# A change to a kernel

A Trainium2 kernel in raw Bass. Each change is traced through the code before it is run; then its result is given, and at the end why.

## The inputs

From the reference program:

~~~python
D_MODEL = 1024
BATCH = 1
SEQ = 256
DEPTH = 2
N_A_LAYERS = (DEPTH + 1) // 2
N_B_LAYERS = DEPTH // 2
DIFF_HEAD_DIM = 64
DIFF_V_DIM = 2 * DIFF_HEAD_DIM
DIFF_HEADS = D_MODEL // DIFF_V_DIM
MOBA_HEAD_DIM = 64
MOBA_HEADS = D_MODEL // MOBA_HEAD_DIM
MOBA_BLOCK = 256
MOBA_TOPK = 3
D_FF = 4 * D_MODEL
REL_BUCKETS = 32
REL_MAX_DIST = 128
REL_HEADS = 2 * DIFF_HEADS
Q_BLOCK = 128
DEEPNORM_ALPHA = (2 * DEPTH) ** 0.25
DEEPNORM_BETA = (8 * DEPTH) ** -0.25
LN_EPS = 1e-5
DEPTH_2 = 1
EPS = 1e-6
NEG_INF = -1e30
FORCE_SCORE = 1e9
ROPE_THETA = 500000.0
A_HEADS = 8
A_KV_HEADS = 2
A_HEAD_DIM = 64
A_ROPE_DIM = A_HEAD_DIM // 4
CMP_LEN = 32
CMP_STRIDE = 16
CMP_HIDDEN = 256
SLC_LEN = 64
SLC_TOPK = 16
WINDOW = 512
A_WIDTH = A_HEADS * A_HEAD_DIM
A_KV_WIDTH = A_KV_HEADS * A_HEAD_DIM
B_HEADS = 8
Q_LORA = 256
KV_LORA = 128
B_NOPE = 64
B_ROPE = 32
B_V = 64
B_QK = B_NOPE + B_ROPE
B_WIDTH = B_HEADS * B_V
MIX_WIDTH = A_WIDTH + B_WIDTH
IN_WIDTH = sum(IN_SIZES)
P_HEADS = 8
def setup_inputs(seed=0):
    out = dict(first_inputs(seed))
    for name, value in second_inputs(seed + 1).items():
        if name != "x":
            out[name + "_2"] = value
    return out
def setup_inputs(seed=0):
    import zlib
    import numpy as np
    out = dict(_drawn_inputs(seed))
    spreads = {}
    factors = {'lam_a': 8.0,
     'subln_a': 8.0,
     'norm1_gain_2': 3.508,
     'nsa_q_gain_2': 8.0,
     'nsa_kc_gain_2': 8.0,
     'nsa_ks_gain_2': 8.0,
     'nsa_kw_gain_2': 8.0,
     'mla_q_lora_gain_2': 8.0,
     'mla_kv_lora_gain_2': 6.851,
     'mla_q_gain_2': 8.0,
     'mla_k_gain_2': 8.0,
     'out_gain_a_2': 5.706,
     'out_gain_b_2': 5.029,
     'norm2_gain_2': 8.0,
     'peer_w_q_2': 5.319,
     'peer_sub_keys_2': 5.234,
     'peer_u_2': 5.833,
     'peer_v_2': 5.228}
    for name, (base, spread) in spreads.items():
        noise = np.random.default_rng([zlib.crc32(name.encode()), seed]).standard_normal(out[name].shape)
        drawn = base * np.exp(spread * noise) if base else spread * noise
        out[name] = __import__('jax').numpy.asarray(drawn.astype(out[name].dtype))
    for name, factor in factors.items():
        out[name] = (out[name] * factor).astype(out[name].dtype)
    return out
~~~

## The kernel

This version passes the check below. Parts that the changes do not touch are left out, as marked.

~~~python
from contextlib import ExitStack, contextmanager
import math
import numpy as np
import concourse.bass as bass
from concourse import mybir
F32 = mybir.dt.float32
F32R = mybir.dt.float32r
U32 = mybir.dt.uint32
I32 = mybir.dt.int32
ALU = mybir.AluOpType
ACT = mybir.ActivationFunctionType
X = mybir.AxisListType.X
P = 128
D = 1024
S = 256
NT = S // P
NB = D // P
# ... lines 18 to 65 left out
    count = np.broadcast_to(np.arange(TOPK), (P, TOPK))
# ... lines 67 to 73 left out
        self.engine = engine
# ... lines 75 to 77 left out
    def take(self, name, n=1):
        self.skip(name, n)
        return self.seen[name] if self.trip is None else self.trip * self.per[name] + self.seen[name]
    @contextmanager
    def loop(self, trips, **per):
        before = dict(self.seen)
# ... lines 84 to 91 left out
def spread(ap, *dims):
    return bass.AP(ap.tensor, ap.offset, [list(ap.ap[0])] + [list(d) for d in dims])
# ... lines 94 to 97 left out
def build(nc, T, out):
    with ExitStack() as ctx:
        sems = {}
        def sem(name):
            if name not in sems:
                sems[name] = ctx.enter_context(nc.semaphore(name))
            return sems[name]
# ... lines 105 to 151 left out
        hT = sb("hT", [P, NB, S])
# ... lines 153 to 214 left out
        gain1_turned, gain2_turned, query_eps = piece(8), piece(8), piece(2)
# ... lines 216 to 237 left out
        hT_first = relu[:, :, :].rearrange("p a n -> p (a n)").rearrange("p (c s) -> p c s", c=NB)
# ... lines 239 to 259 left out
        ps = [ctx.enter_context(nc.psum_tensor(f"ps{i}", [P, HALF], F32)) for i in range(8)]
# ... lines 261 to 377 left out
        def _(pe):
# ... lines 379 to 387 left out
            def turn_pair(j, bank):
                for cc in range(2):
                    for t in range(NT):
                        last = pe.transpose(ps[bank][:, cc * S + t * P:cc * S + t * P + P],
                                            nat[:, t, (2 * j + cc) * P:(2 * j + cc + 1) * P], ident)
                last.then_inc(sem("turned_s"), 1)
            def turn_over(src, ready=None, split=False, then_wait=None):
                for t in range(NT):
                    if then_wait and t:
                        landed(then_wait)
                    for c in range(NB):
# ... lines 399 to 404 left out
                        if t == NT - 1 and c % 2:
                            last.then_inc(sem("turned_s" if split else "turned_v" if c < 4 else "turned_a"), 1)
            def keep_turning(bank, n):
                for _ in range(n):
                    pe.transpose(ps[bank][:, 0:P], ident, ident)
            def hT_ready():
                pe.wait_ge(sem("hT_v"), count.take("hT_v", 2))
# ... lines 412 to 484 left out
            def scores(q, k, banks, rows_of=lambda m: slice(64 * m, 64 * m + 64)):
                for m in range(2):
                    pe.matmul(ps[banks[m]][:, 0:P], q(m)[:, 0:P], k(m)[:, 0:P], start=True, stop=True)
                for m in range(2):
                    pe.matmul(ps[banks[m]][:, P:384], q(m)[:, P:S], k(m)[:, 0:S], start=True, stop=True)\
# ... lines 490 to 629 left out
                pe.sem_inc(sem("w1_used"), 1)
                pe.sem_inc(sem("mlp_done"), 1)
            def mlp():
                up(0, first=True, pair=3)
                up(1)
                down(0, first=True)
                up(0)
                down(1)
                up(1)
                with count.loop((N_CHUNK - 4) // 2, w0_split=4, w1_split=4, act_ready=2):
                    down(0)
                    up(0)
                    down(1)
                    up(1)
                last_downs()
            def key_queries(half):
                if half == 0:
                    landed(f"ring{PEER_SLOT}")
                w = ring[:, PEER_SLOT, :].rearrange("p (c n) -> p c n", n=256)
                for c in range(NB):
                    last = pe.matmul(ps[4 + half][:, 0:S], w[:, c, half * P:(half + 1) * P], hT[:, c, :],
                                     start=(c == 0), stop=(c == NB - 1))
                last.then_inc(sem("peer_q_done"), 1)
            def key_scores(j):
                pe.wait_ge(sem("pq_ready"), count.take("pq_ready", 4))
                pe.sem_inc(sem(f"ring{PEER_SLOT}_used"), 1)
                for t in range(NT):
                    for half in range(2):
                        last = pe.matmul(ps[7][:, t:t + 1], pq_sq[:, half * S + t * P:half * S + t * P + P], ones,
                                         start=(half == 0), stop=(half == 1))
                last.then_inc(sem("peer_sq_done"), 1)
                for t in range(NT):
                    for half in range(2):
                        last = pe.matmul(ps[6][:, (2 * t + half) * P:(2 * t + half + 1) * P],
                                         pq[:, half * S + t * P:half * S + t * P + P],
                                         keysT[:, bass.ds(j * (2 * P) + half * P, P)], start=True, stop=True)
                last.then_inc(sem("key_scores_done"), 1)
            def add_experts(t, ks, final=False):
                for k in ks:
                    pe.wait_ge(sem("diag_ready"), count.take("diag_ready"))
                    for n in range(2):
                        last = pe.matmul(ps[2 * t + n][:, :], diag[:, k % N_DIAG, :],
                                         slots[k][:, D + n * HALF:D + (n + 1) * HALF],
                                         start=False, stop=(final and k == TOPK - 1), skip_group_check=True)
                        if final and t == 1 and k == TOPK - 1 and n == 0:
                            last.then_inc(sem("v_used"), 1)
                    last.then_inc(sem("v_used"), 1)
            def unit(t, head=None, final=False):
                if head is None:
                    add_experts(t, range(TOPK), final)
                    return
                key_queries(0)
                add_experts(t, range(2))
                key_queries(1)
                add_experts(t, range(2, 6))
# ... lines 685 to 699 stand in the diff
                    for c in range(NB):
                        last = pe.matmul(ps[banks[half]][:, 0:P], w[:, c, half * P:(half + 1) * P], turned(c),
                                         start=(c == 0), stop=(c == NB - 1))
                    last.then_inc(sem("peer_q_done"), 1)
            def first_tile(half, t):
                return slice(half * S + t * P, half * S + t * P + P)
            def first_squares(t):
                for half in range(2):
                    last = pe.matmul(ps[7][:, t:t + 1], pq_sq[:, first_tile(half, t)], ones, start=(half == 0),
                                     stop=(half == 1))
                last.then_inc(sem("peer_sq_done"), 1)
            def first_scores(t):
                for half in range(2):
                    last = pe.matmul(ps[6][:, (2 * t + half) * P:(2 * t + half + 1) * P], pq[:, first_tile(half, t)],
                                     keysT_first[:, half * P:(half + 1) * P], start=True, stop=True)
                last.then_inc(sem("key_scores_done"), 1)
            def turn_out(n, bank):
                half, t = divmod(n, NT)
                pe.wait_ge(sem("nat_ready"), count.take("nat_ready"))
                for c in range(4):
                    last = pe.transpose(ps[bank][:, c * P:(c + 1) * P], nat[:, t, (4 * half + c) * P:(4 * half + c + 1) * P],
                                        ident)
                last.then_inc(sem("turned_s"), 1)
            def out_product(k, c):
                t = k // 2
                cut = slice((k % 2) * HALF, (k % 2 + 1) * HALF)
                last = product(ps[k][:, :], [x[:, c, t * P:(t + 1) * P] for x in (hT_high, hT_low)],
                               [x[c // 2][c % 2][:, cut] for x in (w_out_high, w_out_low)], start=(c == 0), stop=(c == NB - 1))
                if c == NB - 1:
                    last.then_inc(sem("acc_ready"), 1)
            def turn_keys(blocks, bank):
                for n, b in enumerate(blocks):
                    last = pe.transpose(ps[bank][:, n * P:(n + 1) * P], keys[:, b, :], ident)
                last.then_inc(sem("keys_turned"), 1)
            def out_and_first_choice():
                pe.wait_ge(sem("hT_split"), count.take("hT_split"))
                pe.wait_ge(sem("w0_split"), count.take("w0_split", 4))
                for c in range(4):
                    out_product(0, c)
                turn_out(2, 6)
                for c in range(4):
                    out_product(1, c)
                turn_out(3, 7)
                pe.wait_ge(sem("hT_split"), count.take("hT_split", 2))
                pe.wait_ge(sem("w0_split"), count.take("w0_split", 2))
                for k in range(2):
                    for c in (4, 5):
                        out_product(k, c)
                pe.wait_ge(sem("w1_split"), count.take("w1_split", 2))
                for k in range(2):
                    for c in (6, 7):
# ... lines 751 to 770 stand in the diff
                pe.wait_ge(sem("peer_set"), count.take("peer_set"))
                first_squares(0)
                for c in range(4, NB):
                    out_product(3, c)
# ... lines 775 to 781 stand in the diff
                pe.wait_ge(sem("key_scores_taken"), count.take("key_scores_taken"))
                first_squares(1)
                first_scores(1)
                pe.wait_ge(sem("keysT_ready"), count.take("keysT_ready", 5))
                for k in range(4):
                    pe.matmul(ps[k][:, :], zeros, hT[:, 0:2, :].rearrange("p c s -> p (c s)"), start=True, stop=False,
                              skip_group_check=True)
                unit(0, 1)
                unit(1)
                with count.loop(P_HEADS - 2, diag_ready=32, key_scores_taken=1, pq_ready=4, ring2_landed=16) as i:
                    unit(0, i + 2)
                    unit(1)
                unit(0, final=True)
                unit(1, final=True)
            def nsa_unit(branch, f):
                g = f // 2
                at = (C_VS, C_VW)[branch] + g * HD
                return (lambda m: hT[64 * m:64 * m + 64, f, :], lambda m: hT[64 * m:64 * m + 64, 4 + 2 * branch + g, :],
                        lambda m, t: proj[:, t, at:at + HD])
            def mla_unit(f):
                return (lambda m: mqT[:, 2 * f + m, :], lambda m: mkT[:, 2 * f + m, :],
                        lambda m, t: val[:, t, (2 * f + m) * HD:(2 * f + m + 1) * HD])
            def hybrid_attention():
                def in_product(c, k):
                    a = (k % 4) * HALF
                    z = min(a + HALF, C_END)
                    last = product(ps[k][:, 0:z - a], [x[:, c, (k // 4) * P:(k // 4) * P + P] for x in (hT_high, hT_low)],
                                   [x[:, a:z] for x in w_in_pairs[w_in_place[c]]], start=(c == 0), stop=(c == NB - 1))
                    if c == NB - 1:
                        last.then_inc(sem("v_side_done" if k < 4 else "a_side_done"), 1)
                    return last
                def take_in(c, half):
                    name = w_in_names[c]
                    pe.wait_ge(sem(name + "_split"), count.take(name + "_split"))
                    if half:
                        pe.sem_inc(sem(f"ring{c % 4}_used"), 1)
                turn_tile(h, 0)
                pe.wait_ge(sem("hT_split"), count.take("hT_split"))
                for c in range(3):
                    if c == 2:
                        turn_tile(h, 1)
                    for k in range(4):
                        if k % 2 == 0:
                            take_in(c, k // 2)
                        in_product(c, k)
                pe.wait_ge(sem("hT_split"), count.take("hT_split", 3))
                for c in range(NB):
                    for n, k in enumerate((4, 5, 6, 7) if c < 3 else (0, 1, 4, 5, 2, 3, 6, 7)):
                        if c >= 3 and n % 4 == 0:
                            take_in(c, n // 4)
                        last = in_product(c, k)
                    if c < 5:
                        last.then_inc(sem(w_in_names[c] + "_used"), 1)
                pe.wait_ge(sem("a_side_done"), count.take("a_side_done", 4))
                pe.sem_inc(sem("w1_used"), 1)
                pe.wait_ge(sem("proj_v"), count.take("proj_v", 4))
# ... lines 838 to 895 left out
                for c in range(NB):
# ... lines 897 to 903 left out
                    if c % 2:
                        last.then_inc(sem("turned_a"), 1)
# ... lines 906 to 911 left out
                for t in range(NT):
                    for f in range(4):
                        last = pe.matmul(ps[6][:, (4 * t + f) * 60:(4 * t + f + 1) * 60], hT[:, f, t * P:(t + 1) * P], kcT,
# ... lines 915 to 931 left out
                def turn_low_rank(n, bank):
                    if n < 2:
                        pe.wait_ge(sem("mqk_ready"), count.take("mqk_ready"))
                    for head in range(2):
                        for t in range(NT):
                            last = pe.transpose(ps[bank][0:QK, head * S + t * P:head * S + t * P + P],
# ... lines 938 to 975 left out
        def _(sc):
            count = Count(sc)
            def take_turned():
                for c in range(2, 4):
                    sc.wait_ge(sem("turned_a"), count.take("turned_a"))
                    sc.activation(hT[:, 2 * c:2 * c + 2, :], ps[4 + c][:, :].rearrange("p (c s) -> p c s", c=2), ACT.Copy)\
                        .then_inc(sem("hT_a"), 1)
            def take_tile(t):
                for c in range(2, 4):
                    sc.wait_ge(sem("turned_a"), count.take("turned_a"))
                    sc.activation(hT[:, 2 * c:2 * c + 2, t * P:(t + 1) * P],
# ... lines 987 to 1095 left out
                for k in range(2):
                    sc.wait_ge(sem("acc_ready"), count.take("acc_ready"))
                    sc.activation(val[:, 1, k * HALF:(k + 1) * HALF], ps[2 + k][:, :], ACT.Copy).then_inc(sem("val_a"), 1)
                take_projection(0, 0)
                qk_high(1, 0)
                take_projection(0, 1)
                qk_high(1, 1)
                with count.loop(3, sco_ready=8, proj_ready=4, probT_a_turned=2, qk0_landed=16, qk1_landed=16):
                    attend_block(0)
                    attend_block(1)
                exps(0)
                take_projection(1, 0)
                sc.wait_ge(sem("qk_split1"), count.take("qk_split1", 8))
                split_high(0, 1, halves=(0,))
                take_probT()
                split_high(0, 1, halves=(1,))
                take_projection(1, 1)
                exps(1)
                take_turned_high(reverse=True, pairs=(0, 1))
                split_high(1, 3, halves=(0,))
                take_probT()
                split_high(1, 3, halves=(1,))
            def final_split():
                sc.wait_ge(sem("raw3_landed"), count.take("raw3_landed", 16))
                for half in range(2):
                    sc.activation(final_high[half], ring[:, 3, half * D:(half + 1) * D], ACT.Copy).then_inc(sem("w_high"), 1)
            def out_and_mlp():
                take_turned_high(reverse=True, pairs=(2,))
                split_high(2, 2)
                take_turned_high(reverse=True, pairs=(3,))
                split_high(3, 1, "w1_used")
                split_high(0, 3, "w0_used")
                count.skip("acc_ready", 4)
                layer_norm()
                take_turned_high()
                split_high(2, 1, "w1_used")
                def step(b, more=True, first=False):
                    if first:
                        split_high(2 * b + 1, 0, "up_ready")
                    elif more:
                        split_high(2 - 2 * b, 1, "up_ready")
                    else:
                        final_split()
                        sc.wait_ge(sem("up_ready"), count.take("up_ready"))
                    sc.activation(relu[:, b, :], ps[4 + b][:, :], ACT.Relu).then_inc(sem("relu_ready"), 1)
                    sc.wait_ge(sem("relu_ready"), count.take("relu_ready"))
                    sc.activation(act_high[:, b, :], relu[:, b, :], ACT.Square).then_inc(sem("act_high"), 1)
                    if more and not first:
                        split_high(2 * b + 1, 0, "w0_used")
                step(0, first=True)
                grow_residual()
                with count.loop(N_CHUNK // 2 - 1, up_ready=2, relu_ready=2, w0_used=2, raw0_landed=16, raw1_landed=16,
                                raw2_landed=16, raw3_landed=16):
                    step(1)
                    step(0)
                step(1, more=False)
# ... lines 1152 to 1158 stand in the diff
            def first_queries(t, banks):
                for half in range(2):
                    sc.wait_ge(sem("peer_q_done"), count.take("peer_q_done"))
                    for dst, func in ((pq, ACT.Copy), (pq_sq, ACT.Square)):
                        sc.activation(dst[:, half * S + t * P:half * S + t * P + P], ps[banks[half]][:, 0:P], func)\
                            .then_inc(sem("pq_ready"), 1)
            def turned_high(n, bank):
                half, t = divmod(n, NT)
                sc.wait_ge(sem("turned_s"), count.take("turned_s"))
                sc.activation(hT_high[:, 4 * half:4 * half + 4, t * P:(t + 1) * P],
                              ps[bank][:, :].rearrange("p (c s) -> p c s", c=4), ACT.Copy).then_inc(sem("hT_high"), 1)
            def half_squares(n):
                half, t = divmod(n, NT)
                sc.wait_ge(sem("norm_due"), count.take("norm_due"))
                sc.activation(tmp[:, t, 0:HALF], nat[:, t, half * HALF:(half + 1) * HALF], ACT.Square,
                              accum_out=sq_sum[:, n:n + 1]).then_inc(sem("squares_summed"), 1)
            def out_and_first_choice():
                turned_high(0, 4)
                half_squares(2)
                turned_high(1, 5)
                half_squares(3)
                turned_high(2, 6)
                turned_high(3, 7)
                sc.wait_ge(sem("keys_turned"), count.take("keys_turned"))
                sc.activation(keysT_first, ps[4][:, 0:2 * P], ACT.Copy).then_inc(sem("keysT_ready"), 1)
                take_rows(0, 6)
                square_sum(0)
                first_queries(0, (0, 1))
                for n, bank in enumerate((4, 5, 0, 1)):
                    at = slice(2 * P + n * HALF, min(2 * P + (n + 1) * HALF, 2048))
                    sc.wait_ge(sem("keys_turned"), count.take("keys_turned"))
                    sc.activation(keysT[:, at], ps[bank][:, 0:at.stop - at.start], ACT.Copy).then_inc(sem("keysT_ready"), 1)
                square_sum(1)
                take_rows(1, 3)
                sc.activation(hT[:, :, 0:P], hT_first, ACT.Copy).then_inc(sem("keysT_ready"), 1)
                first_queries(1, (2, 3))
            def take_queries():
                for half in range(2):
                    sc.wait_ge(sem("peer_q_done"), count.take("peer_q_done"))
                    for dst, func in ((pq, ACT.Copy), (pq_sq, ACT.Square)):
                        sc.activation(dst[:, half * S:(half + 1) * S], ps[4 + half][:, 0:S], func)\
                            .then_inc(sem("pq_ready"), 1)
            def diagonals(t, ks, first=False):
                for k in ks:
                    if k >= N_DIAG or not first:
                        sc.wait_ge(sem("v_used"), count.take("v_used"))
                    sc.activation(diag[:, k % N_DIAG, :], ident, ACT.Copy, scale=weight[:, 16 * t + k:16 * t + k + 1])\
                        .then_inc(sem("diag_ready"), 1)
            def gates_of(t, scale=1.0):
                sc.wait_ge(sem("top_ready"), count.take("top_ready"))
                sc.activation(gate_w[:, 16 * t:16 * t + 16], top, ACT.Exp, bias=neg_top, scale=scale,
                              accum_out=mass[:, t:t + 1])\
                    .then_inc(sem("gate_w_ready"), 1)
            def gelu_of(a, z):
                sc.wait_ge(sem("dot_done"), count.take("dot_done", z - a))
                sc.activation(gelu[:, a:z], dots[:, a:z], ACT.Gelu_apprx_tanh).then_inc(sem("gelu_ready"), 1)
# ... lines 1215 to 1241 left out
            def hybrid_attention():
# ... lines 1243 to 1287 left out
                for c in range(4):
                    sc.wait_ge(sem("turned_a"), count.take("turned_a"))
                    if c < 2:
                        last = sc.activation(hT[:, 2 * c:2 * c + 2, :], ps[c][:, :].rearrange("p (c s) -> p c s", c=2),
                                             ACT.Copy)
                    else:
                        for half in range(2):
                            last = sc.activation(hT[half * HD:half * HD + HD, 2 * c:2 * c + 2, :],
# ... lines 1296 to 1306 left out
                def take_low_rank(n, bank):
                    sc.wait_ge(sem("m_turned_a"), count.take("m_turned_a"))
                    sc.activation((mqT, mkT)[n % 2][:, 2 * (n // 2):2 * (n // 2) + 2, :],
                                  ps[bank][0:QK, :].rearrange("p (h s) -> p h s", h=2), ACT.Copy).then_inc(sem("mT_a"), 1)
# ... lines 1311 to 1354 left out
        def _(po):
# ... lines 1356 to 1384 left out
            loads = [(pos_i[:, 0:2], bass.AP(pos.tensor, 0, [[1, P], [P, NT]])),
# ... lines 1386 to 1397 left out
                     (gain2_turned, T["norm2_gain_2"][0].rearrange("(c p) -> p c", p=P))]
# ... lines 1399 to 1476 left out
            po.sem_inc(sem("ring2_used"), 1)
            split_out(1, 3, "x_landed")
            po.wait_ge(sem("m_turned_a"), count.take("m_turned_a", 8))
            split_out(2, 0, "front_landed", half_rms)
            half_rms(2)
            half_rms(3)
            row_rms(0)
            def alone():
                po.sem_inc(sem("gathers_due"), 1)
            def gather(t, k):
                po.indirect_dma_start(slots[k], None, T["peer_uv"],
                                      bass.IndirectOffsetOnAxis(ap=expert[:, 16 * t + k:16 * t + k + 1], axis=0))\
                    .then_inc(sem(f"uv{k}_landed"), 16)
            def unit(t, power_at=None):
                po.wait_ge(sem("experts_ready"), count.take("experts_ready"))
                alone()
                for k in range(TOPK):
                    po.wait_ge(sem("v_used"), count.take("v_used"))
                    alone()
                    gather(t, k)
                    if k == power_at:
                        power(ms_out[:, 0:2], ms_in[:, 0:2], "ms_ready", "rms_ready")
            def first_unit():
                po.wait_ge(sem("experts_ready"), count.take("experts_ready"))
                alone()
                for k in range(4):
                    gather(0, k)
                power(ms_out[:, 0:1], ms_in[:, 0:1], "ms_ready", "rms_ready")
                row_rms(1)
                for k in range(4, 8):
                    gather(0, k)
                po.wait_ge(sem("experts_ready"), count.take("experts_ready"))
                alone()
                for k in range(8, 12):
                    gather(0, k)
                power(ms_out[:, 1:2], ms_in[:, 1:2], "ms_ready", "rms_ready")
                po.wait_ge(sem("rows_scaled"), count.take("rows_scaled"))
                po.wait_ge(sem("keysT_ready"), count.take("keysT_ready", 6))
                for k in range(12, TOPK):
                    gather(0, k)
            first_unit()
            unit(1, power_at=9)
            with count.loop(P_HEADS - 2, experts_ready=2, v_used=32, ms_ready=1):
                unit(0)
                unit(1, power_at=9)
            unit(0)
            unit(1)
        @block.vector
        def _(ve):
            count = Count(ve)
            def then(ins):
                ins.then_inc(sem("v_chain"), 1)
                ve.wait_ge(sem("v_chain"), count.take("v_chain"))
            def take_turned():
                for c in range(2):
# ... lines 1532 to 1542 stand in the diff
                    part = slice(2 * c, 2 * c + 2)
                    bank = (4, 5, 4, 6)[c] if reverse else 4 + c
                    dst, src, high = low[:, part, :], ps[bank][:, :], hT_high[:, part, :].bitcast(F32)
                    if reverse:
                        dst, high = (spread(x, (S, 2), (P, NT), (1, P)) for x in (dst, high))
                        src = tokens_reversed(src, (S, 2))
                    else:
                        src = src.rearrange("p (c s) -> p c s", c=2)
                    ve.tensor_tensor(dst, src, high, ALU.subtract).then_inc(sem("hT_split"), 1)
            def split_low(slot, pair, width=2048):
                for half in range(2):
                    ve.wait_ge(sem("w_high"), count.take("w_high"))
                    part = slice(half * D, min((half + 1) * D, width))
                    ve.tensor_tensor(w_split[pair][1][:, part], ring[:, slot, part],
                                     w_split[pair][0][:, part].bitcast(F32), ALU.subtract)\
                        .then_inc(sem(f"w{pair % 2 if pair < 2 else 0}_split"), 1)
            def take_tile_low(t, low=hT_low):
                for n in range(2):
                    ve.wait_ge(sem("hT_high"), count.take("hT_high"))
                    part = slice(4 * n, 4 * n + 4)
                    ve.tensor_tensor(low[:, part, t * P:(t + 1) * P], ps[4 + 2 * t + n][:, :].rearrange("p (c s) -> p c s", c=4),
                                     hT_high[:, part, t * P:(t + 1) * P].bitcast(F32), ALU.subtract).then_inc(sem("hT_split"), 1)
            def v_low(layer, c):
                ve.wait_ge(sem("w_high"), count.take("w_high"))
                high, low = v_parts[layer][c]
                ve.tensor_tensor(low, ring[:, c // 2, (c % 2) * D:(c % 2 + 1) * D], high.bitcast(F32), ALU.subtract)\
                    .then_inc(sem(f"w{c % 2}_split"), 1)
            def qk_low(b, part):
                ve.wait_ge(sem("w_high"), count.take("w_high"))
                ve.tensor_tensor(qk_split[part][1][:, :], qkring[:, b, part * D:(part + 1) * D],
                                 qk_split[part][0][:, :].bitcast(F32), ALU.subtract).then_inc(sem(f"qk_split{part}"), 1)
            def add_bias(b, banks, table):
                for m in range(2):
                    ve.wait_ge(sem("scores_ready"), count.take("scores_ready"))
                    for t, (a, z) in enumerate(((0, P), (P, 384))):
                        ve.tensor_tensor_reduce(sco[:, b, m, a:z], ps[banks[m]][:, a:z], table(m)[:, a:z], 1.0, 3e38,
                                                ALU.add, ALU.min, peak[:, b, m, t:t + 1]).then_inc(sem("sco_ready"), 1)
            def add_rel_bias(b, f):
                for m in range(2):
                    ve.wait_ge(sem("scores_ready"), count.take("scores_ready"))
                    table = bias[:, 2 * f + m, :]
                    for t, (a, z, near) in enumerate(((0, P, table[:, P:S]), (P, 384, table))):
                        ve.tensor_tensor_reduce(sco[:, b, m, a:z], ps[m][:, a:z], near, 1.0, 3e38,
                                                ALU.add, ALU.min, peak[:, b, m, t:t + 1]).then_inc(sem("sco_ready"), 1)
            def take_probT(b):
                ve.wait_ge(sem("probT_v_turned"), count.take("probT_v_turned"))
                ve.tensor_copy(probT[:, 0, :], ps[2][:, 0:384]).then_inc(sem("probT_v"), 1)
            def differential(f, b, meanwhile=lambda: None):
                ve.wait_ge(sem("probs_ready"), count.take("probs_ready", 4))
                then(ve.reciprocal(share[:, b, :, :], total[:, b, :, :]))
                then(ve.tensor_scalar(share[:, b, 1, :], share[:, b, 1, :], lam_exp[:, 2:3], None, ALU.mult))
                ve.wait_ge(sem("weighed"), count.take("weighed"))
                for t in range(NT):
                    then(ve.tensor_scalar(omap[:, t, :], ps[6 + b][:, (2 + t) * P:(3 + t) * P], share[:, b, 1, t:t + 1],
                                          None, ALU.mult))
                for t in range(NT):
# ... lines 1599 to 1796 left out
            def hybrid_attention():
# ... lines 1798 to 1954 left out
                def turned_low(n, bank):
# ... lines 1956 to 1958 left out
                    ve.tensor_tensor(hT_low[:, part[0], part[1]], ps[bank][:, :].rearrange("p (c s) -> p c s", c=4),
# ... lines 1960 to 2139 left out
                                        scalar=mass[:, t:t + 1], in1=gelu[:, a:z], op0=ALU.mult, op1=ALU.mult)\
                    .then_inc(sem("weight_ready"), 1)
            def unit(t, more=False, first=False):
                dot(t, 0)
                if not first:
                    weights_of(1 - t, 12, 16)
                gates_in(t)
                dot(t, 1)
                if first:
                    first_key_scores(1)
                first_eights(1 - t)
                dot(t, 2)
                second_eights()
                dot(t, 3)
                best_pairs()
                dot(t, 4)
                weights_of(t, 0, 4)
                next_pairs()
                dot(t, 5)
                pick(0)
                dot(t, 6)
                pick(1)
                name_experts(1 - t)
                dot(t, 7)
                dot(t, 8)
                weights_of(t, 4, 8)
                for k in range(9, 13):
                    dot(t, k)
                weights_of(t, 8, 12)
                if more:
                    query_rms()
                for k in range(13, 16):
                    dot(t, k)
            def add_peer(t, n):
                for k in range(2):
                    ve.wait_ge(sem("v_used"), count.take("v_used", n if k == 0 else t))
                    part = h[:, t, k * HALF:(k + 1) * HALF]
                    ve.tensor_tensor(part, part, ps[2 * t + k][:, :], ALU.add).then_inc(sem("y_ready"), 1)
            def last_unit():
                dot(1, 0)
                weights_of(0, 12, 16)
                gates_in(1)
                for a, z in LAST_GROUPS:
                    for k in range(max(a, 1), z):
                        dot(1, k)
                    weights_of(1, a, z)
                    if z == 8:
                        add_peer(0, (N_UNITS - 1) * TOPK)
                add_peer(1, TOPK)
            def row_scale(t):
                ve.wait_ge(sem("rms_ready"), count.take("rms_ready"))
                return ve.scalar_tensor_tensor(out=nat[:, t, :], in0=h[:, t, :], scalar=ms_out[:, 4 + t:5 + t],
                                               in1=wide_gain[:, 2, :], op0=ALU.mult, op1=ALU.mult)
            def peer():
                ve.memset(zeros, 0.0)
# ... lines 2195 to 2206 stand in the diff
                first_query_rms(1)
                unit(0, more=True, first=True)
                unit(1)
                per = {f"uv{k}_landed": 32 for k in range(TOPK)}
                with count.loop(P_HEADS - 2, gate_w_ready=2, gelu_ready=8, rms_ready=1, key_scores_done=1,
                            peer_sq_done=1, v_chain=CHOOSE_STEPS, **per):
                    unit(0, more=True)
                    unit(1)
                unit(0)
                last_unit()
            def differential_weight():
                ve.wait_ge(sem("lam_landed"), count.take("lam_landed", 32))
                for n in range(2):
                    ve.tensor_tensor_reduce(lam_prod, lam_in[:, 128 * n:128 * n + 64], lam_in[:, 128 * n + 64:128 * n + 128],
                                            1.0, 0.0, ALU.mult, ALU.add, lam_sum[:, n:n + 1]).then_inc(sem("lam_summed"), 1)
                    ve.wait_ge(sem("lam_summed"), count.take("lam_summed"))
                ve.wait_ge(sem("lam_exp"), count.take("lam_exp"))
                then(ve.scalar_tensor_tensor(out=lam_exp[:, 2:3], in0=lam_exp[:, 1:2], scalar=-LAM_INIT,
                                             in1=lam_exp[:, 0:1], op0=ALU.add, op1=ALU.subtract))
                then(ve.tensor_scalar(subln, subln, 1.0 - LAM_INIT, None, ALU.mult))
            ve.wait_ge(sem("bias_in_landed"), count.take("bias_in_landed", 32))
            then(ve.tensor_scalar(relb_sb[0:32, :], relb_sb[0:32, :], -1.0, None, ALU.mult))
            ve.memset(relb_sb[32:33, :], BIG).then_inc(sem("relb_set"), 1)
            attention_layer(differential)
            ve.sem_inc(sem("nat_ready"), 1)
            out_and_mlp(0)
            attention_layer(plain)
            ve.sem_inc(sem("nat_ready"), 1)
            out_and_mlp(2)
            ve.wait_ge(sem("small_landed"), count.take("small_landed", 16 * N_SMALL))
            in_low(0)
            layer_norm_by_tile(3, meanwhile=[lambda: in_low(1, (0,)), lambda: take_tile_low(0), lambda: in_low(1, (1,))])
            ve.sem_inc(sem("norm_due"), 2)
            in_low(2)
            take_tile_low(1)
            angles()
            for gain, scale in ((gain_q, -(HD ** -0.5)), (gain_mq, -(QK ** -0.5))):
                then(ve.tensor_scalar(gain, gain, scale, None, ALU.mult))
            for c in range(3, NB):
                in_low(c)
            ve.wait_ge(sem("gains_landed"), count.take("gains_landed", 48))
            hybrid_attention()
            peer()
def kernel(**inputs):
    import concourse.bacc as bacc
    from concourse.bass_utils import run_bass_kernel_spmd
    nc = bacc.Bacc("TRN2", target_bir_lowering=False, num_devices=1)
    arrays = {name: np.ascontiguousarray(value) for name, value in inputs.items()}
    peer_u, peer_v, peer_w_q = (arrays.pop(f"peer_{name}_2")[0] for name in ("u", "v", "w_q"))
    arrays.update(peer_uv=np.concatenate([peer_u, peer_v], axis=1),
                  peer_wq=np.ascontiguousarray(peer_w_q.reshape(NB, P, P_HEADS, 256).transpose(2, 1, 0, 3)
                                               .reshape(P_HEADS, P, 2048)))
    def by_chunk(w):
        return np.ascontiguousarray(w.reshape(4, 2, P, D).transpose(0, 2, 1, 3).reshape(4, P, 2 * D))
    def by_head_pair(q, k):
        both = np.stack([q, k]).reshape(2, NB, P, NB, P)
        return np.ascontiguousarray(both.transpose(3, 2, 0, 1, 4).reshape(NB, P, 2 * D))
    w_in_a, w_kv, w_q = arrays.pop("w_in_a")[0], arrays.pop("w_kv_shared"), arrays.pop("w_q_b")[0]
    arrays.update(v_a=by_chunk(w_in_a[:, 2 * D:]), qk_a=by_head_pair(w_in_a[:, :D], w_in_a[:, D:2 * D]),
                  v_b=by_chunk(w_kv[:, D:]), qk_b=by_head_pair(w_q, w_kv[:, :D]))
    arrays.update(const=shape_constants(), buckets=bucket_table(), freqs=rope_frequencies())
# ... lines 2268 to 2274 left out
~~~

## The check

Each version is built for the chip and then run in the instruction-level simulator with its race detector on. The run must end, and the outputs must be finite and agree with the reference within bounds. A version can fail by a data race, a semaphore race, a deadlock, NaN or inf, wrong values, a read of memory that it has not written, or a refusal by the build. The simulator fills memory that was never written with NaN and refuses most reads of bytes that still belong to an earlier tile.

## Change 1, to the kernel above

~~~diff
--- before.py
+++ after.py
@@ -685,15 +685,15 @@
                 pe.wait_ge(sem("key_scores_taken"), count.take("key_scores_taken"))
                 key_scores(head)
                 add_experts(t, range(6, TOPK))
-            def turn_rows(t, banks):
-                for c in range(NB):
+            def turn_rows(t, banks, half):
+                for c in range(4 * half, 4 * half + 4):
                     if c % 4 == 0:
                         pe.wait_ge(sem("h_ready"), count.take("h_ready"))
                     last = pe.transpose(ps[banks[c // 4]][:, (c % 4) * P:(c % 4 + 1) * P], h[:, t, c * P:(c + 1) * P], ident)
-                    if c % 4 == 3:
-                        last.then_inc(sem("turned_v" if c < 4 else "turned_a"), 1)
+                    if c in (3, 5, 7):
+                        last.then_inc(sem("turned_v" if c < 6 else "turned_a"), 1)
             def first_queries(t, banks, turned):
-                pe.wait_ge(sem("hT_v"), count.take("hT_v"))
+                pe.wait_ge(sem("hT_v"), count.take("hT_v", 2))
                 pe.wait_ge(sem("hT_a"), count.take("hT_a"))
                 w = ring[:, PEER_SLOT, :].rearrange("p (c n) -> p c n", n=256)
                 for half in range(2):
@@ -751,20 +751,19 @@
                         out_product(k, c)
                 pe.wait_ge(sem("pe_table_landed"), count.take("pe_table_landed", 16))
                 turn_keys((0, 1), 4)
+                turn_rows(0, (5, 6), 0)
                 out_product(2, 0)
+                turn_rows(0, (5, 6), 1)
                 out_product(2, 1)
-                turn_rows(0, (5, 6))
-                out_product(2, 2)
-                out_product(2, 3)
                 landed(f"ring{PEER_SLOT}")
                 first_queries(0, (0, 1), lambda c: hT_first[:, c, :])
-                out_product(3, 0)
+                out_product(2, 2)
                 pe.wait_ge(sem("pq_ready"), count.take("pq_ready", 4))
                 pe.wait_ge(sem("keysT_ready"), count.take("keysT_ready"))
                 first_scores(0)
-                out_product(3, 1)
-                out_product(3, 2)
-                out_product(3, 3)
+                out_product(2, 3)
+                for c in range(4):
+                    out_product(3, c)
                 pe.wait_ge(sem("hT_split"), count.take("hT_split"))
                 for c in range(4, NB):
                     out_product(2, c)
@@ -775,7 +774,8 @@
                 for n, bank in enumerate((4, 5, 0, 1)):
                     turn_keys(range(2 + 4 * n, min(6 + 4 * n, 2 * P_HEADS)), bank)
             def peer():
-                turn_rows(1, (2, 3))
+                for half in range(2):
+                    turn_rows(1, (2, 3), half)
                 first_queries(1, (2, 3), lambda c: hT[:, c, P:S])
                 pe.wait_ge(sem("pq_ready"), count.take("pq_ready", 4))
                 pe.sem_inc(sem(f"ring{PEER_SLOT}_used"), 1)
@@ -1152,7 +1152,7 @@
                 count.skip("acc_ready", 4)
             def take_rows(t, bank):
                 sc.wait_ge(sem("turned_a"), count.take("turned_a"))
-                for c in range(4, NB):
+                for c in range(6, NB):
                     last = sc.activation(hT_first[:, c, :] if t == 0 else hT[:, c, P:S], ps[bank][:, (c - 4) * P:(c - 3) * P],
                                          ACT.Copy, scale=gain2_turned[:, c:c + 1])
                 last.then_inc(sem("hT_a"), 1)
@@ -1532,11 +1532,11 @@
                     ve.wait_ge(sem("turned_v"), count.take("turned_v"))
                     ve.tensor_copy(hT[:, 2 * c:2 * c + 2, :], ps[4 + c][:, :].rearrange("p (c s) -> p c s", c=2))\
                         .then_inc(sem("hT_v"), 1)
-            def take_rows(t, bank):
+            def take_rows(t, bank, a, z):
                 ve.wait_ge(sem("turned_v"), count.take("turned_v"))
-                ve.tensor_tensor(hT_first[:, 0:4, :] if t == 0 else hT[:, 0:4, P:S],
-                                 ps[bank][:, :].rearrange("p (c s) -> p c s", c=4), spread(gain2_turned, (1, 4), (0, P)),
-                                 ALU.mult).then_inc(sem("hT_v"), 1)
+                ve.tensor_tensor(hT_first[:, a:z, :] if t == 0 else hT[:, a:z, P:S],
+                                 ps[bank][:, 0:(z - a) * P].rearrange("p (c s) -> p c s", c=z - a),
+                                 spread(gain2_turned[:, a:z], (1, z - a), (0, P)), ALU.mult).then_inc(sem("hT_v"), 1)
             def take_turned_low(low=hT_low, reverse=False, pairs=range(4)):
                 for c in pairs:
                     ve.wait_ge(sem("hT_high"), count.take("hT_high"))
@@ -2195,12 +2195,14 @@
                 then(ve.memset(ones, 1.0))
                 ve.sem_inc(sem("peer_set"), 1)
                 add_out(0)
-                take_rows(0, 5)
+                take_rows(0, 5, 0, 4)
+                take_rows(0, 6, 4, 6)
                 then(row_scale(0))
                 first_choice()
                 first_query_rms(0)
                 add_out(1)
-                take_rows(1, 2)
+                take_rows(1, 2, 0, 4)
+                take_rows(1, 3, 4, 6)
                 ve.wait_ge(sem("rms_ready"), count.take("rms_ready"))
                 ve.tensor_scalar(neg_top, top[:, 0:1], ms_out[:, 0:1], -1.0, ALU.mult, ALU.mult).then_inc(sem("top_ready"), 1)
                 row_scale(1).then_inc(sem("rows_scaled"), 1)
~~~

### Trace

1. Hunks in order.
- PE `turn_rows`: takes `half`, transposes four blocks per call. Increments move from c = 3, 7 to c = 3, 5 (`turned_v`) and 7 (`turned_a`). `first_queries` takes two `hT_v`.
- PE `out_and_first_choice`: `turn_rows(0, (5, 6), 0/1)` is moved ahead and interleaved with `out_product(2, 0/1)`; `out_product(2, 2/3)` and `(3, 0..3)` move later. Banks 5, 6, 2, 3, 0, 1.
- PE `peer`: `turn_rows(1, (2, 3), half)` for both halves.
- ScalarE `take_rows`: c runs 6..7 instead of 4..7.
- VectorE `take_rows(t, bank, a, z)`: general slice of `hT_first`/`hT`, of `ps[bank]` and of `gain2_turned`.
- VectorE `peer`: added `take_rows(0, 6, 4, 6)` and `take_rows(1, 3, 4, 6)`.

2. Shapes and indices. For a = 4, z = 6: the output is `hT_first[:, 4:6, :]`, [128, 2, 128]; the input `ps[6][:, 0:256]` as [128, 2, 128]; the gain is `gain2_turned[:, 4:6]` spread (1, 2), (0, 128), keeping the slice's offset. PE puts c = 4 at columns 0:128 and c = 5 at 128:256 of `banks[1]`, which matches. ScalarE reads `(c - 4) * P:(c - 3) * P`, that is 256:384 and 384:512, for c = 6, 7. All eight blocks have a writer. One PSUM input, one SBUF input, SBUF output: legal for VectorE.

3. Counts per tile. `turned_v`: two increments (c = 3, 5), two takes. `turned_a`: one and one. `hT_v`: two increments, taken with n = 2. `hT_a`: one and one. `h_ready`: taken at c = 0 and c = 4, two per tile as before. Each semaphore keeps a single incrementing engine in these lines, so no wait can be met by a foreign increment. With V the value of `turned_v` before this phase, VectorE waits for V+1, V+2 (tile 0) and V+3, V+4 (tile 1), assuming `skip` adds n to `seen`; its body is left out.

4. Does the PE reordering make a cycle? The first `h_ready` wait now stands before `out_product(2, 0)`. `add_out(0)` is left out; `out_product(0, 7)` and `(1, 7)`, which raise `acc_ready` for tile 0, are issued before `turn_keys((0, 1), 4)` in both versions. `out_product(2, 0..3)` and `(3, 0..3)` raise nothing, since only `c == NB - 1` increments. Each bank's chain still runs c = 0 to 7 in order with `start` at c = 0: bank 2 gets 0, 1, 2, 3, 4..7; bank 3 gets 0..3 and then `range(4, NB)`. The printed lines show no cycle and no broken accumulation.

5. Are banks 5 and 6 free for the earlier transposes? The move crosses only `out_product(2, 0)` and `(2, 1)`, which contain no printed wait. The waits ahead of the transposes are the same set (`hT_split`, `w*_split`, `nat_ready`, `pe_table_landed`, `h_ready`), so the move removes no ordering.

6. Bank 6, tile 0, PE against VectorE. `turn_rows(0, (5, 6), 1)` issues, after `h_ready`:
- c = 4 into `ps[6][:, 0:128]`
- c = 5 into `ps[6][:, 128:256]`, `then_inc(turned_v)`, value V+2
- c = 6 into `ps[6][:, 256:384]`
- c = 7 into `ps[6][:, 384:512]`, `then_inc(turned_a)`

VectorE's `take_rows(0, 6, 4, 6)` waits only for V+2 and then reads `ps[6][:, 0:256]` on all 128 partitions. Is that read ordered against the writes of c = 6 and c = 7? PE has no wait between c = 5 and c = 7, so the writes do not follow the read. VectorE waits on nothing raised at or after c = 6 before the read: its earlier waits are V+1 and whatever `add_out(0)` takes, and `add_out(0)` must finish its part for PE to pass `h_ready` at c = 4. The read and two transposes into the same bank and the same four quadrants are unordered. The columns are disjoint, but the Trainium skill, "PSUM — Partial Sum Buffer", states that two engines on one bank × quadrant collide even at different addresses, and that guarding must go by bank. In the old code c = 7 released bank 6 whole, and VectorE touched only bank 5, released at c = 3. This is a new bank conflict.

7. Bank 6, VectorE against ScalarE. ScalarE waits for `turned_a` (c = 7) and reads `ps[6][:, 256:512]` in two activations. VectorE reads `ps[6][:, 0:256]` after V+2. ScalarE's `take_rows` has no wait on `hT_v`, and VectorE's has none on `hT_a` or `turned_a`. ScalarE's preceding wait is `keys_turned`, raised by PE before the transposes. The same page counts a ScalarE read against a VectorE read of one bank × quadrant as a collision. VectorE may still be in `take_rows(0, 5, 0, 4)` when c = 7 ends, so its bank 6 read can fall right on ScalarE's. A second unordered pair.

8. Tile 1 repeats both. `turn_rows(1, (2, 3), 1)` writes c = 4..7 into bank 3; `take_rows(1, 3, 4, 6)` reads `ps[3][:, 0:256]` after V+4 at c = 5, while c = 6, 7 go to `ps[3][:, 256:512]`, and ScalarE's `take_rows(1, 3)` reads those columns after c = 7.

9. Later reuse of these banks. `first_scores(0)` writes `ps[6]` after `first_queries(0, ...)`, which waited for `hT_v` twice and `hT_a`, so both readers are finished. `first_queries(1, (2, 3), ...)` overwrites banks 2 and 3 behind the same two waits. Closed by `count.take("hT_v", 2)`.

10. SBUF side. VectorE now writes `hT_first[:, 4:6, :]` and `hT[:, 4:6, P:S]`, bytes ScalarE wrote before. PE reads them after `hT_v`. ScalarE's copy `sc.activation(hT[:, :, 0:P], hT_first, ...)` follows `first_queries(0, ...)`, whose `peer_q_done` comes from matmuls behind both `hT_v` takes. Whether earlier users of `hT[:, 4:6]` or the `relu` bytes are done depends on aliasing in lines left out; the writes come after V+2 and V+4, late in PE's stream. VectorE's neighbours `take_rows(0, 5, 0, 4)` and `row_scale(0)` touch other bytes.

11. Weighing. Counts, shapes and accumulation chains hold, so no refusal, deadlock or unwritten read is seen. The first fault in program order is step 6: VectorE's read of bank 6, released at c = 5, with no semaphore against the transposes c = 6 and 7 into that bank; step 7 follows at once. The lack of ordering is in the program on every schedule. The remaining doubt is whether the detector tracks PSUM by bank or by bytes, which the Trainium skill does not say; by bytes alone the version would be clean. The forecast is a PSUM bank conflict on bank 6, reported as a data race.

Verdict before the run: it fails with a data race (chance of passing: 12 in 100).

### Result

The version failed with a data race.

~~~text
PsumBankConflict: PSUM bank conflict (core 0): DVE READ(ps6) and the earlier PE WRITE(ps6) both use PSUM bank 6, partitions 0-31, and nothing orders them: the earlier instruction is PE instruction #4605 and engine DVE is only synchronized with PE instructions through #4603.
Prior Instruction I-3536 :  PE Matmult out=[dt.float32@ps6_set+384:[[512, 128], [1, 128]]] in=[dt.float32@const_set:[[650, 128], [1, 128]], dt.float32@h_set+896:[[2048, 128], [1, 128]]] start_tensor_calc=True stop_tensor_calc=True is_transpose=True tile_size=(128, 128) tile_position=(0, 0)  update:S[turned_a]++1
Current Instruction I-7390 : DVE TensorTensor wait:S[turned_v]>=2 out=[dt.float32@relu_set+512:[[1024, 128], [1, 256]]] in=[dt.float32@ps6_set:[[512, 128], [1, 256]], dt.float32@small_set+1792:[[1952, 128], [1, 2], [0, 128]]] op=AluOpType.mult  update:S[hT_v]++1
~~~

## Trying a fix

Step 6 found it: I-7390 reads `ps6`, ordered only through #4603 (c = 5), against #4605 (c = 7, `ps6_set+384`). Steps 7 and 8 add ScalarE and bank 3. The repair releases VectorE at c = 7 and ScalarE only after `hT_v`.

~~~diff
--- before.py
+++ after.py
@@ -691,8 +691,9 @@
                         pe.wait_ge(sem("h_ready"), count.take("h_ready"))
                     last = pe.transpose(ps[banks[c // 4]][:, (c % 4) * P:(c % 4 + 1) * P], h[:, t, c * P:(c + 1) * P], ident)
-                    if c in (3, 5, 7):
-                        last.then_inc(sem("turned_v" if c < 6 else "turned_a"), 1)
+                    if c % 4 == 3:
+                        last.then_inc(sem("turned_v"), 1)
             def first_queries(t, banks, turned):
                 pe.wait_ge(sem("hT_v"), count.take("hT_v", 2))
+                pe.sem_inc(sem("turned_a"), 1)
                 pe.wait_ge(sem("hT_a"), count.take("hT_a"))
                 w = ring[:, PEER_SLOT, :].rearrange("p (c n) -> p c n", n=256)
~~~

Each tile still gives two `turned_v`, two `hT_v`, one `turned_a` and one `hT_a`. VectorE reads the second bank after all its transposes, and ScalarE after VectorE, for both tiles. VectorE needs nothing from ScalarE's `take_rows` before its two reads, so the added PE link closes no cycle in the printed lines. The remaining risk is a second hazard: VectorE's newly written `relu` bytes, or an order that left-out lines took from the old release. Chance of passing: 86 in 100.

The patched version passed the check.

The run confirms the two edits of the patch together (the move of `turned_v` and the added `sem_inc`); neither was tested alone, and the patched version was not run on a chip. The patch cures the fault and keeps the split of six blocks for VectorE and two for ScalarE, and the earlier transposes. It gives up VectorE's release at c = 5. ScalarE now also waits behind `landed(f"ring{PEER_SLOT}")` on tile 0, which the bank does not need; a separate semaphore from VectorE to ScalarE would avoid that.

## Why change 1 failed

The deciding rule is that two engines on one bank × quadrant must be ordered whatever the addresses, reads against reads included. The Trainium skill, "PSUM — Partial Sum Buffer", states it. By that page a chip is harmed too when the accesses overlap in time: `PSUM_COLLISION` is raised and colliding reads mostly return wrong data (not run). Before the change each bank had one reader, released after the bank's fourth transpose.

The trace in hindsight. Step 6 decided it, and step 7 holds too: it gives the pair that a release at c = 7 alone would leave. The result settles step 11's doubt: the detector tracks the bank, not bytes alone. `turned_v>=2` gives V = 0 in step 3. The pairs of steps 7 and 8 were not reported, since the run stopped first; the patched version orders them. Resting on left-out lines: step 3 (`skip`), steps 4 and 6 (`add_out`), step 5 (`product`), step 10 (aliasing of `hT` and `relu`).

To carry over. When the evacuation of a PSUM bank is split by columns between engines, or its semaphore moves to an earlier transpose, check that each read is ordered, before or after, against every PE write into that bank × quadrant. Check also that the two readers are ordered against each other, in either order.
